# A change to a kernel

A Trainium2 kernel in raw Bass. Each change is traced through the code before it is run; then its result is given, and at the end why.

## The inputs

From the reference program:

~~~python
D_MODEL = 1024
BATCH = 1
SEQ = 512
DEPTH = 2
CTX_LEN = 256
GRID_W = 64
HEAD_DIM = 64
N_GROUPS = 4
GROUP_HEADS = D_MODEL // (N_GROUPS * HEAD_DIM)
GW = GROUP_HEADS * HEAD_DIM
D_MIX = N_GROUPS * GW
DIFF_HALF = HEAD_DIM // 2
Q_BLOCK = 128
ROPE_BASE = 10000.0
DECAY_LORA = 64
ICLR_LORA = 64
GATE_LORA = 128
RWKV_GN_EPS = 64e-5
RWKV_COLS = 3 * GW + 2 * DECAY_LORA + 2 * ICLR_LORA + GATE_LORA
GDN_CONV = 3
GDN_CHUNK = 64
GDN_COLS = 4 * GW + 4 * GROUP_HEADS
WIN_H = 8
WIN_W = 16
ATTN_COLS = 3 * GW
IN_COLS = ATTN_COLS + RWKV_COLS + GDN_COLS + ATTN_COLS
PEER_HEADS = 8
PEER_KEYS = 128
PEER_EXPERTS = PEER_KEYS * PEER_KEYS
PEER_QDIM = 256
PEER_HALF = PEER_QDIM // 2
PEER_TOPK = 16
PEER_BLOCK = 128
DN_ALPHA = (2 * DEPTH) ** 0.25
DN_BETA = (8 * DEPTH) ** -0.25
LN_EPS = 1e-5
kernel_name = 'hybrid_diffusion_parallel_groups_peer'
F32 = jnp.float32
~~~

The reference program's inputs, by name, type and shape:

~~~text
x: float32 [1, 512, 1024]
c: float32 [1, 1024]
ctx: float32 [1, 256, 1024]
c_ctx: float32 [1024]
w_ada: float32 [2, 1024, 6144]
b_ada: float32 [2, 6144]
w_in: float32 [2, 1024, 3728]
w_out: float32 [2, 1024, 1024]
ln_mix_g: float32 [2, 1024]
ln_mix_b: float32 [2, 1024]
ln_ffn_g: float32 [2, 1024]
ln_ffn_b: float32 [2, 1024]
diff_lam: float32 [2, 4, 32]
diff_norm_g: float32 [2, 64]
rwkv_mu: float32 [2, 2, 1152]
rwkv_w0: float32 [2, 2, 256]
rwkv_w2: float32 [2, 2, 64, 256]
rwkv_a0: float32 [2, 2, 256]
rwkv_a2: float32 [2, 2, 64, 256]
rwkv_g2: float32 [2, 128, 256]
rwkv_kk: float32 [2, 256]
rwkv_ka: float32 [2, 256]
rwkv_rk: float32 [2, 4, 64]
rwkv_ln_g: float32 [2, 256]
rwkv_ln_b: float32 [2, 256]
gdn_conv: float32 [2, 3, 768]
gdn_a_log: float32 [2, 2, 4]
gdn_dt_bias: float32 [2, 2, 4]
gdn_norm_g: float32 [2, 64]
nat_rpb: float32 [2, 4, 15, 31]
peer_wq: float32 [2, 1024, 2048]
peer_keys: float32 [2, 8, 2, 128, 128]
peer_u: float32 [2, 16384, 1024]
peer_v: float32 [2, 16384, 1024]
~~~

## The kernel

This version passes the check below. Parts that the changes do not touch are left out, as marked.

~~~python
from contextlib import ExitStack, contextmanager
import numpy as np
import concourse.bass as bass
import concourse.mybir as mybir
F32 = mybir.dt.float32
U32 = mybir.dt.uint32
ALU = mybir.AluOpType
ACT = mybir.ActivationFunctionType
X = mybir.AxisListType.X
P = 128
D = 1024
SEQ = 512
CTX = 256
TOK = CTX + SEQ
TILES = TOK // P
CTX_TILES = CTX // P
DEPTH = 2
GRID_W = 64
HD = 64
HEADS = 4
GW = HEADS * HD
# ... lines 22 to 31 left out
KT = D // P
SCAN_CHUNKS = [(COL_B + n * 439, min(439, COL_D - COL_B - n * 439)) for n in range(5)]
# ... lines 34 to 36 left out
C = 64
# ... lines 38 to 40 left out
PH, PK, TOPK = 8, 128, 16
EXPERTS = PK * PK
SLOTS = PH * TOPK
# ... lines 44 to 52 left out
    same = (i[:, None] // C) == (i[None, :] // C)
# ... lines 54 to 57 left out
    both = lambda m: np.stack([m.T, m])
# ... lines 59 to 67 left out
    for part, pos in ((0, t // GRID_W), (1, t % GRID_W)):
        ang = pos.astype(np.float32)[:, None] * inv
        for half in (0, 1):
# ... lines 71 to 92 left out
def stage(nc, *names, pool_dmas=False):
    with ExitStack() as es:
        sems = [es.enter_context(nc.semaphore(n)) for n in names]
# ... lines 96 to 118 left out
    def link(ins):
        count[0] += 1
        ins.then_inc(sem, 1)
        eng.wait_ge(sem, count[0])
        return ins
# ... lines 124 to 140 left out
    act.activation(spare, x, ACT.Square, bias=mv[:, 1:2], accum_out=mv[:, 2:3]).then_inc(squared, 1)
# ... lines 142 to 164 left out
        row = es.enter_context(sbuf(nc, 0, "ada_rows", [P, rounds, 256]))
        ps = es.enter_context(psum(nc, 0, "ada_ps", [P, rounds, 512]))
# ... lines 167 to 215 left out
        sb = lambda n, sh: es.enter_context(sbuf(nc, l, n, sh))
# ... lines 217 to 223 left out
        sb = lambda n, sh: es.enter_context(sbuf(nc, l, "qk_" + n, sh))
# ... lines 225 to 227 left out
        ps = es.enter_context(psum(nc, l, "qk_ps", [P, 2, 2, 4, P]))
        pairs = lambda x: x.rearrange("p (h g two e) -> p h g two e", h=8, two=2, e=8)
# ... lines 230 to 296 left out
def attend_stage(nc, l, t, s, b, consts):
    tiles = list(range(CTX_TILES, TILES)) + (list(range(CTX_TILES)) if l + 1 < DEPTH else [])
    pairs = [(i, h) for i in tiles for h in range(HEADS)]
# ... lines 300 to 306 left out
    with ExitStack() as es:
        sb = lambda n, sh: es.enter_context(sbuf(nc, l, "at_" + n, sh))
# ... lines 309 to 317 left out
        ps = es.enter_context(psum(nc, l, "at_ps", [P, 8, 512]))
# ... lines 319 to 321 left out
        TURN, OUT = 6, 7
        with stage(nc, "scoreA_done", "scoreD_done", "expA_done", "expD_done", "maxA_ready", "maxD_ready", "probsA_ready", "probsD_ready", "bias0_in", "bias1_in",
# ... lines 324 to 390 left out
            def _(pe):
                def score_A(x):
# ... lines 393 to 395 left out
                    for c0 in range(0, keys_of(x), 512):
                        c1 = min(keys_of(x), c0 + 512)
                        for u in range(2):
                            at = 64 * (h % 2) + 32 * u
                            mm = pe.matmul(slotsA[:, u, c0:c1], b["qA"][at:at + 32, h // 2, i * P:(i + 1) * P], b["kA"][at:at + 32, h // 2, c0:c1], start=True, stop=True)
                            if c1 == keys_of(x):
                                mm.then_inc(scoreA_done, 1)
                def score_D(x):
# ... lines 404 to 407 left out
                    for c0 in range(0, keys_of(x), 512):
                        c1 = min(keys_of(x), c0 + 512)
                        mm = pe.matmul(slotD[:, c0:c1], b["qD"][at:at + 64, h // 2, i * P:(i + 1) * P], b["kD"][at:at + 64, h // 2, c0:c1], start=True, stop=True)
# ... lines 411 to 420 left out
                def weigh(x, g):
# ... lines 422 to 427 left out
                    for kt in range(nk):
                        mm = pe.matmul(ps[:, OUT, g * GW + h * HD:g * GW + (h + 1) * HD], pt[:, kt, :], v[:, kt, h * HD:(h + 1) * HD], start=(kt == 0), stop=(kt == nk - 1))
                    mm.then_inc(av_done, 1)
                def ada_round(m):
# ... lines 432 to 434 left out
                    for k in range(KT):
                        for g in range(4):
                            mm = pe.matmul(ada_out[32 * g:32 * g + 32], cond[:, k, :], aw[:, m % 2, k, g * 256:(g + 1) * 256], start=(k == 0), stop=(k == KT - 1))
# ... lines 438 to 597 left out
AS_ROWS = ({1: 0, 2: 1, 4: 2}, {5: 0, 6: 1})
# ... lines 599 to 610 left out
    first, end = col, col + wide
# ... lines 612 to 644 left out
    parts, at = {}, 0
# ... lines 646 to 655 left out
def inflow_stage(nc, l, t, s, opening, consts):
# ... lines 657 to 671 left out
    def needed(i):
        last = 1 if i < CTX_TILES else min(i + 1, TILES - 1)
        return max([order_of[r] for r in products if jobs[r][0] == "scan" and jobs[r][1] <= last], default=-1)
    with ExitStack() as es:
        sb = lambda n, sh: es.enter_context(sbuf(nc, l, "pp_" + n, sh))
# ... lines 677 to 694 left out
        ps = es.enter_context(psum(nc, l, "pp_ps", [P, 8, 512]))
        RING_AT, TURN, RAW_W, RAW_A, GSUMS = 4, 0, 1, 2, 3
# ... lines 697 to 706 left out
        with stage(nc, *names, pool_dmas=True) as (block, *sems):
# ... lines 708 to 732 left out
            def _(sp):
# ... lines 734 to 743 left out
                def load_weights(n):
                    if n >= 2:
                        sp.wait_ge(ring_done, last_of[load_before(n)] + 1)
                    col, wide = loads[n]
                    sp.dma_start(w[places[n]][:, :, 0:wide], wv[:, :, col:col + wide]).then_inc(w_in[places[n]], 16)
                def load_tile(i):
                    last = needed(i)
# ... lines 751 to 756 left out
                    rows = lambda shift: slice(p_row(i) + shift, p_row(i) + shift + P)
# ... lines 758 to 824 left out
            def _(pe):
                def turn(r):
                    i, half = jobs[r][1:]
# ... lines 828 to 832 left out
                def product(r):
                    i, n, load = jobs[r][1:]
                    lo, hi = read_columns(l, i, *chunk_of(jobs[r]))
# ... lines 836 to 840 left out
                    for k in range(KT):
                        mm = pe.matmul(ps[:, RING_AT + r % 4, lo:hi], uT[:, k, i * P:(i + 1) * P], w[places[load]][:, k, lo:hi], start=(k == 0), stop=(k == KT - 1))
# ... lines 843 to 867 left out
                def sum_decays(i):
                    pe.wait_ge(gates_ready, 2 * i + 1)
                    for d in range(2):
                        mm = pe.matmul(ps[:, RAW_W, d * GW:(d + 1) * GW], consts["sums"][:, d, :], sg[:, d], start=True, stop=True)
# ... lines 872 to 888 left out
            def _(act):
# ... lines 890 to 893 left out
                def keep(r):
                    act.wait_ge(ring_done, r + 1)
                    if jobs[r][0] == "norm":
                        i, half = jobs[r][1:]
                        if half == 0 and i == first_of[kind_of(i)]:
                            act.wait_ge((mod0_in, mod1_in)[kind_of(i)], 32)
                        for k in range(4 * half, 4 * half + 4):
                            by = mod[:, kind_of(i), :, k:k + 1]
# ... lines 902 to 905 left out
                    col, wide = chunk_of(jobs[r])
                    lo, hi = read_columns(l, i, col, wide)
# ... lines 908 to 929 left out
                def sigmoids(i):
# ... lines 931 to 937 left out
                    act.activation(post[:, i % 2, 1], ps[:, TURN, 0:GW], ACT.Copy).then_inc(g_copied, 1)
# ... lines 939 to 942 left out
                def decays(i):
# ... lines 944 to 947 left out
                    act.activation(flat(e_in), ps[:, RAW_W, :], ACT.Exp, scale=DECAY).then_inc(exps_ready, 1)
                    act.activation(flat(e_neg), ps[:, RAW_W, :], ACT.Exp, scale=-DECAY).then_inc(exps_ready, 1)
                    act.activation(flat(e_ex), flat(ex), ACT.Exp, scale=DECAY).then_inc(exps_ready, 1)
                    act.wait_ge(sums_done, 2 * i + 2)
                    act.activation(flat(dec), ps[:, RAW_A, :], ACT.Exp, scale=DECAY).then_inc(exps_ready, 1)
# ... lines 953 to 982 left out
            def _(v):
# ... lines 984 to 991 left out
                def prepare(i):
# ... lines 993 to 1062 left out
                    for d in range(2):
# ... lines 1064 to 1066 left out
                        last = v.tensor_tensor(to_turn(turn_out, d, 3), halves_of(e_in[:, d]), halves_of(r), ALU.mult)
# ... lines 1068 to 1078 left out
                    for d in range(2):
# ... lines 1080 to 1085 left out
                        for n, (src, by) in ((5, (gk, egap)), (6, (gval, beta))):
                            last = v.tensor_tensor(as_rows(gout, d, AS_ROWS[1][n]), heads_of(src), heads_bc(by[:, hs]), ALU.mult)
# ... lines 1088 to 1098 left out
SLOTS_IN = 4
# ... lines 1100 to 1113 left out
def load_factors(eng, s, i, rp, gp, y, landed):
    eng.dma_start(rp, s["rwpost"][i]).then_inc(landed, 16)
    eng.dma_start(gp, s["gdpost"][i]).then_inc(landed, 16)
    for col in (0, 3 * GW):
        eng.dma_start(y[:, col:col + GW], s["y"][i * P:(i + 1) * P, col:col + GW]).then_inc(landed, 16)
# ... lines 1119 to 1146 left out
def chunk_stage(nc, l, t, s, wq, w_first, lent, consts):
    first = mix_tiles(l)[0]
# ... lines 1149 to 1153 left out
    with ExitStack() as es:
        sb = lambda n, sh: es.enter_context(sbuf(nc, l, "ch_" + n, sh))
        near, joins, eye = sb("near", [P, 2, 2, C]), sb("joins", [P, 6, 2, C]), sb("eye", [P, C])
# ... lines 1157 to 1160 left out
        col = [sb(f"col{u}", [P, 2, 2, 2]) for u in range(SLOTS_IN)]
        dec_in = [sb(f"dec_in{u}", [P, N4]) for u in range(SLOTS_IN)]
        tp = [[sb(f"tp{k}_{u}", [P, N4, TURNED[k], C]) for u in range(3)] for k in range(2)]
        at = [sb(f"at{k}", [P, N4, C]) for k in range(2)]
# ... lines 1165 to 1169 left out
        diag, near_dd, all_dd = [sb(n, [P, N4, C]) for n in ("diag", "near_dd", "all_dd")]
# ... lines 1171 to 1173 left out
        ps = es.enter_context(psum(nc, l, "ch_ps", [P, 8, 2, N4, C]))
        G_BANKS, B_BANK, S_BANK, O_BANK = (0, 1, 2), (3, 4), (5, 6), 7
        half = lambda x, b: x[b * C:(b + 1) * C]
# ... lines 1177 to 1187 left out
        with stage(nc, *names, *[f"nat_in{u}" for u in range(SLOTS_IN)]) as (block, *sems):
# ... lines 1189 to 1202 left out
            def store_output(eng, c, k, b):
                n, back = kept.index(c), 11 - c if c < CTX_CHUNKS else 23 - c
                for d, place in ((0, c), (1, back)):
                    eng.dma_start(s["scan"][k, d, place].rearrange("t (a b e) -> b t a e", a=2, b=2)[b],
                                  half(oo[n % 2], b)[:, k, 2 * d:2 * d + 2]).then_inc(stored[n % 2], 16)
# ... lines 1208 to 1212 left out
            def _(sp):
                def load(c):
# ... lines 1215 to 1220 left out
                    for d, chunk in enumerate((c, 15 - c)):
                        sp.dma_start(col[u][:, :, d], s["gdcol"][chunk, d].rearrange("b t (w a) -> (b t) w a", w=2)).then_inc(nat_in[u], 16)
# ... lines 1223 to 1233 left out
                def load_first():
# ... lines 1235 to 1242 left out
                    last = 3 if first < CTX_TILES else used
                    for u in range(2):
                        sp.wait_ge(stored[u], 16 * 8 * len([c for n, c in enumerate(kept) if c <= last and n % 2 == u]))
# ... lines 1246 to 1292 left out
            def _(pe):
                of = lambda x: lambda n, b: half(x, b)[:, n, :]
                natural = lambda c, k, q: lambda n, b: half(by_rows(c, k, q), b)[:, n // 2, n % 2, :]
                rows = lambda c, k, q: lambda n, b: half(tp[k][c % 3], b)[:, n, q, :]
                def products(out, *terms):
                    for head in heads:
                        for i, (left, right) in enumerate(terms):
                            mm = pe.matmul(out(*head), left(*head), right(*head), start=(i == 0), stop=(i == len(terms) - 1))
                    return mm
                def output_term(j, left, right, first=False, last=False):
                    for n, b in heads:
                        mm = pe.matmul(of(ps[:, O_BANK, j])(n, b), left(n, b), right(n, b), start=(first and n == 0), stop=(last and n == N4 - 1))
                    return mm
                def differences(c):
                    pe.wait_ge(diag_ready, c + 1)
# ... lines 1308 to 1310 left out
                    pe.matmul(ps[:, G_BANKS[1], 0].rearrange("p n c -> p (n c)"), consts["sums"][:, 2, :],
                              diag[:].rearrange("p n c -> p (n c)"), start=True, stop=True).then_inc(dg_done, 1)
# ... lines 1313 to 1348 left out
                def right_side(c, k):
# ... lines 1350 to 1353 left out
                    if k == 0:
                        nat_here(pe, c)
                        pe.wait_ge(g_kept, 2 * c + 2)
                        products(of(ps[:, S_BANK[0], 0]), (rows(c, 0, 0), of(st[0])), (of(akt[c % 3]), natural(c, 0, 4))).then_inc(rhs_done, 1)
                    else:
                        products(of(ps[:, S_BANK[1], 0]), (rows(c, 1, 0), of(st[1]))).then_inc(rhs_done, 1)
                def state_output(c, n):
                    if c in kept:
# ... lines 1362 to 1365 left out
                        elif n == 1:
                            output_term(1, rows(c, 1, 4), of(st[1])).then_inc(so_done, 1)
# ... lines 1368 to 1379 left out
                def outputs(c):
                    if c in kept:
                        output_term(0, of(rkb[c % 3][:, 1]), of(nn[0]))
                        output_term(1, of(qk[c % 3]), of(nn[1]), last=True).then_inc(o_done, 1)
# ... lines 1384 to 1437 left out
            def _(act):
                def keep_xy(c, lev):
                    for k in range(2):
                        act.wait_ge(xy_done[k], STEPS * c + lev)
                        act.activation(my[k][:], ps[:, B_BANK[k], 0], ACT.Copy).then_inc(xy_ready[k], 1)
                def decays(c):
# ... lines 1444 to 1446 left out
                    act.activation(dec1[c % 3][:], col[c % SLOTS_IN][:, 1].rearrange("p d a -> p (d a)"), ACT.Exp).then_inc(dec_ready, 1)
                    act.wait_ge(du_ready, 2 * c + 1)
                    act.activation(near_dd[:], near_dd[:], ACT.Exp, scale=-1.0).then_inc(dd_ready, 1)
                    act.wait_ge(du_ready, 2 * c + 2)
                    act.activation(all_dd[:], all_dd[:], ACT.Exp).then_inc(dd_ready, 1)
                def keep_right(c):
                    act.wait_ge(rhs_done, 2 * c + 1)
                    act.activation(rhs[0][:], ps[:, S_BANK[0], 0], ACT.Copy).then_inc(rhs_ready[0], 1)
                def keep_solution(c):
                    act.wait_ge(n_done, 2 * c + 1)
                    act.activation(nn[0][:], ps[:, S_BANK[0], 0], ACT.Copy, scale=-1.0).then_inc(nn_ready[0], 1)
                def keep_outputs(c):
                    if c in kept:
# ... lines 1460 to 1463 left out
                        act.activation(oo[n % 2][:], ps[:, O_BANK], ACT.Copy).then_inc(o_ready, 1)
                load_untr(act, 0, 1)
                for b in range(2):
                    act.dma_start(half(eye, b), t["k_ident"][b * C:(b + 1) * C, b * C:(b + 1) * C]).then_inc(masks_in, 16)
# ... lines 1468 to 1495 left out
            def _(v):
# ... lines 1497 to 1507 left out
                def diagonal(c):
# ... lines 1509 to 1511 left out
                    v.tensor_tensor(diag[:], eye_s, gc(c), ALU.mult).then_inc(diag_ready, 1)
# ... lines 1513 to 1539 left out
                def mask_last(c):
                    v.wait_ge(g_done, 2 * c + 2)
                    for j in range(2):
                        ins = v.tensor_tensor(by_pair(rkb[c % 3][:, j]), by_pair(ps[:, G_BANKS[2], j]), over_pairs(near[:, 1]), ALU.mult)
                        if j == 0:
                            link(ins)
                    ins.then_inc(g_kept, 1)
# ... lines 1547 to 1641 left out
def outflow_stage(nc, l, t, s, b, w_first, w_rest, wq, lent, consts):
    tiles = mix_tiles(l)
# ... lines 1644 to 1647 left out
    with ExitStack() as es:
        sb = lambda n, sh: es.enter_context(sbuf(nc, l, "mx_" + n, sh))
        g, bb, gate = sb("g", [P, D]), sb("b", [P, D]), lent[:, 1, 2 * D:3 * D]
# ... lines 1651 to 1657 left out
        spare = b["sc"][:].rearrange("p a b -> p (a b)")[:, 0:D]
        ps = es.enter_context(psum(nc, l, "mx_ps", [P, 8, 512]))
# ... lines 1660 to 1663 left out
        with stage(nc, *names, *ROUTE_SEMS) as (block, *sems):
# ... lines 1665 to 1670 left out
            def _(sp):
# ... lines 1672 to 1685 left out
                def load_gate(j):
                    if j == 0 or changes(j):
                        if j:
                            sp.wait_ge(z_ready, j)
                        sp.dma_start(gate[:], over_rows(s["mods"][l][kind_of(tiles[j]), 2 * D:3 * D])).then_inc(gate_in, 16)
# ... lines 1691 to 1704 left out
                sp.dma_start(b["mod"][:], over_rows(s["mods"][l][kind_of(tiles[0]), 3 * D:5 * D]).rearrange("p (a n) -> p a n", a=2)).then_inc(r["q"]["mod_in"], 16)
# ... lines 1706 to 1724 left out
            def _(pe):
# ... lines 1726 to 1734 left out
                def mix(j):
# ... lines 1736 to 1738 left out
                    for k in range(KT):
                        if j == 0 and k >= 2 and k % 2 == 0:
                            pe.wait_ge(w_in[k // 2], 16)
                        for h in range(2):
                            mm = pe.matmul(ps[:, mix_bank(j) + h, :], yT[j % 2][:, k, :], w(k)[:, h * 512:(h + 1) * 512], start=(k == 0), stop=(k == KT - 1))
                    mm.then_inc(mix_done, 1)
# ... lines 1745 to 1760 left out
            def _(act):
# ... lines 1762 to 1774 left out
                def turned_y(j):
                    if j >= 2:
                        act.wait_ge(mix_done, j - 1)
                    for h in range(2):
                        act.wait_ge(turn_done, 2 * j + h + 1)
                        act.activation(yT[j % 2][:, 4 * h:4 * h + 4, :].rearrange("p k n -> p (k n)"), ps[:, 4 + h], ACT.Copy).then_inc(yT_ready, 1)
# ... lines 1781 to 1811 left out
            def _(v):
# ... lines 1813 to 1876 left out
                else:
# ... lines 1878 to 1880 left out
                    post_first(2)
                    route_steps(8, 11)
                    post_last(2)
                    route_steps(11, 14)
                    post_first(3)
                    route_steps(14, 15)
# ... lines 1887 to 1892 stand in the diff
    link(v.max(vals[:, 0:8], src))
    link(v.max_index(inds[:, 0:8], vals[:, 0:8], src))
    link(v.match_replace(out=spare, in_to_replace=vals[:, 0:8], in_values=src, imm_value=-3e38))
    link(v.max(vals[:, 8:16], spare))
    link(v.max_index(inds[:, 8:16], vals[:, 8:16], spare))
ROUTE_SEMS = ["tb_in", "mod_in", "mod_free", "var_ready", "std_ready", "tb_ready", "tr_done", "tbT_ready", "q_done", "q_ready",
# ... lines 1899 to 1904 stand in the diff
    b = {"keys": sb("keys", [P, PH * 2 * PK]), "tb": [sb(f"tb{u}", [P, D]) for u in range(2)], "mod": sb("mod", [P, 2, D]),
         "slot": [sb(f"slot{u}", [P, SLOTS], U32) for u in range(3)], "gates": [sb(f"gates{u}", [P, SLOTS]) for u in range(2)],
         "iota": sb("iota", [P, TOPK]), "tbT": sb("tbT", [P, KT, P]), "qT": sb("qT", [P, 2, 4, P]), "sc": sb("sc", [P, NS, PK]),
         "sc2": sb("sc2", [P, TOPK * TOPK]), "stats": sb("stats", [P, 2, 6]), "mv": sb("mv", [P, 8]),
         "top": sb("top", [P, NS, TOPK]), "topi": sb("topi", [P, NS, TOPK], U32), "topf": sb("topf", [P, NS, TOPK]),
         "best": sb("best", [P, PH, TOPK]), "pos": sb("pos", [P, PH, TOPK], U32),
# ... lines 1911 to 1916 stand in the diff
    pe.wait_ge(q["tb_ready"], n + 1)
    if n:
        pe.wait_ge(q["q_ready"], 4 * n)
    for h in range(2):
        for k in range(4):
            kk = 4 * h + k
            tr = pe.transpose(ps[:, r["tr_banks"][h], k * P:(k + 1) * P], b["tb"][p % 2][:, kk * P:(kk + 1) * P], r["consts"]["ident"][:])
        tr.then_inc(q["tr_done"], 1)
def route_query(pe, r, p, hp):
    b, q, ps, n, banks = r["b"], r["q"], r["ps"], p - r["first"], r["q_banks"]
# ... lines 1927 to 1931 left out
    for k in range(KT):
        mm = pe.matmul(ps[:, banks[g % len(banks)], x * P:(x + 1) * P], r["wq"][:, k, hp * P:(hp + 1) * P], b["tbT"][:, k, :], start=(k == 0), stop=(k == KT - 1))
    if x == 3:
        mm.then_inc(q["q_done"], 1)
# ... lines 1936 to 1938 left out
def route_scores(pe, r, p, g):
    b, q, ps, n, banks = r["b"], r["q"], r["ps"], p - r["first"], r["s_banks"]
# ... lines 1941 to 1943 left out
    for x in range(4):
        hp = 4 * g + x
        mm = pe.matmul(ps[:, banks[g % len(banks)], x * P:(x + 1) * P], b["qT"][:, g % 2, x, :], b["keys"][:, hp * PK:(hp + 1) * PK], start=True, stop=True)
    mm.then_inc(q["s_done"], 1)
# ... lines 1948 to 1951 left out
def route_turned(act, r, p, h):
    b, q, n = r["b"], r["q"], p - r["first"]
    act.wait_ge(q["tr_done"], 2 * n + h + 1)
    act.activation(b["tbT"][:, 4 * h:4 * h + 4, :].rearrange("p k n -> p (k n)"), r["ps"][:, r["tr_banks"][h]], ACT.Copy).then_inc(q["tbT_ready"], 1)
def route_keep_queries(act, r, p, g):
# ... lines 1957 to 1960 left out
    act.activation(b["qT"][:, g % 2].rearrange("p k n -> p (k n)"), r["ps"][:, banks[g % len(banks)]], ACT.Copy).then_inc(q["q_ready"], 1)
def route_keep_scores(act, r, p, g):
# ... lines 1963 to 1966 left out
    act.activation(b["sc"][:, 4 * g:4 * g + 4, :].rearrange("p k n -> p (k n)"), r["ps"][:, banks[g % len(banks)]], ACT.Copy).then_inc(q["s_ready"], 1)
def route_exps(act, r, p, heads=slice(0, PH), ready="gap_ready", done="exp_ready", n=None):
    b, q = r["b"], r["q"]
    act.wait_ge(q[ready], p - r["first"] + 1 if n is None else n)
    act.activation(b["ex"][:, heads], b["best"][:, heads], ACT.Exp).then_inc(q[done], 1)
# ... lines 1972 to 1984 left out
    v.sem_inc(q["tb_ready"], 1)
    v.sem_inc(q["mod_free"], 1)
def route_search(v, link, r, hp):
    b = r["b"]
    top16(v, link, b["sc"][:, hp, :], b["sc2"][:, 0:PK], b["top"][:, hp, :], b["topi"][:, hp, :])
def route_pair(v, link, r, hs):
# ... lines 1991 to 2009 stand in the diff
    nh = hs.stop - hs.start
    cand, posf = b["cand"], b["posf"]
    eq = cand[:, hs].rearrange("p h k n -> p (h k) n")
    flat = lambda z: z.rearrange("p h k -> p (h k)")
    if step == 0:
        link(v.tensor_tensor(eq, flat(posf[:, x, hs]).unsqueeze(2).to_broadcast([P, nh * TOPK, TOPK]),
                             b["iota"][:].unsqueeze(1).to_broadcast([P, nh * TOPK, TOPK]), ALU.is_equal))
    elif step == 1:
        halves = b["topf"][:].rearrange("p (h two) k -> p h two k", two=2)[:, hs, x]
        link(v.tensor_tensor(cand[:, hs], cand[:, hs], halves.unsqueeze(2).to_broadcast([P, nh, TOPK, TOPK]), ALU.mult))
    else:
        link(v.tensor_reduce(flat((b["i0"], b["i1"])[x][:, hs]), eq, X, ALU.add))
def route_finish(v, link, r, p, hs, slot_ready, exp_ready, n):
    b = r["b"]
    i0, i1, ex, r8 = [b[x] for x in ("i0", "i1", "ex", "r8")]
    cols = slice(hs.start * TOPK, hs.stop * TOPK)
    link(v.scalar_tensor_tensor(i0[:, hs], i0[:, hs], float(PK), i1[:, hs], ALU.mult, ALU.add))
    link(v.tensor_scalar(i0[:, hs], i0[:, hs], r["consts"]["layer"][:, 2:3], None, ALU.add))
# ... lines 2028 to 2032 left out
    link(v.tensor_tensor(b["gates"][p % 2][:, cols].rearrange("p (h k) -> p h k", h=hs.stop - hs.start), ex[:, hs],
                         r8[:, 1, hs].unsqueeze(2).to_broadcast([P, hs.stop - hs.start, TOPK]), ALU.mult))
def route_step(v, link, r, p, n):
    q, m, hs = r["q"], p - r["first"], slice(0, PH)
# ... lines 2037 to 2051 left out
def route_part_step(v, link, r, hs, n, scores_kept, slot_ready, exps):
    q, nh = r["q"], hs.stop - hs.start
# ... lines 2054 to 2084 left out
def ahead_pace(l, j, c):
    lo, hi = read_columns(l, j, *SCAN_CHUNKS[c])
    return 1 if hi - lo < 256 else 2
def ahead_steps(l, first):
    places = {name: {} for name in ("norm_first", "root", "norm_last", "turn", "keep_turned", "product", "keep_product")}
    for j in range(AHEAD_TILES):
        at = first + AHEAD_NORMS[j]
        places["norm_first"][at - 12], places["root"][at - 11], places["norm_last"][at - 9] = j, j, j
        for half in range(2):
            places["turn"][at - 7 + 2 * half], places["keep_turned"][at - 6 + 2 * half] = (j, half), (j, half)
    at = first + AHEAD_NORMS[0]
    for n, (j, c) in enumerate(AHEAD_PRODUCTS):
# ... lines 2097 to 2102 left out
def peer_stage(nc, l, t, s, b, wq, place, lent, consts, out):
    tiles = mix_tiles(l)
    NT = len(tiles)
    N = NT * SLOTS
    kind = lambda p: tiles[p] < CTX_TILES
    changes = lambda p: p > 0 and kind(p) != kind(p - 1)
    loads = lambda p: sum(changes(x) for x in range(1, p + 1))
    with ExitStack() as es:
# ... lines 2111 to 2124 stand in the diff
        chunks_ahead = 1 + max(c for _, c in AHEAD_PRODUCTS)
        next_loads = projection_order(l + 1)[1][:2] if going_on else []
        views = opening_views(wq[:].rearrange("p k n -> p (k n)"))
        uT, win, hn, kept_out, amod, astats, amv = [views[n] for n in ("uT", "w", "h", "o", "mod", "stats", "mv")]
        names = ["const_in", "dots_done", "pe_used", "gelu_done", "w_ready", "diag_ready", "res_in", "gate_in", "y_var", "y_std", "z_ready", "stored"]
        with stage(nc, *names, *[f"row_in{k}" for k in range(RING)], *ROUTE_SEMS, *AHEAD_SEMS, pool_dmas=True) as (block, *sems):
            const_in, dots_done, pe_used, gelu_done, w_ready, diag_ready, res_in, gate_in, y_var, y_std, z_ready, stored = sems[:12]
            row_in, rs = sems[12:12 + RING], sems[12 + RING:]
            (ahead_h0, ahead_h1, ahead_mod, ahead_w0, ahead_w1, ahead_var, ahead_std, ahead_u, ahead_turned, ahead_kept,
             ahead_done, ahead_out, ahead_gone0, ahead_gone1, ahead_next) = sems[12 + RING + len(ROUTE_SEMS):]
# ... lines 2135 to 2143 left out
            def row_here(eng, n):
                eng.wait_ge(row_in[n % RING], 16 * (n // RING + 1))
            @block.gpsimd
            def _(pool):
                for n in range(N):
                    if n % SLOTS == 0 and n:
                        pool.wait_ge(slot_ready, n // SLOTS)
# ... lines 2151 to 2157 left out
                    gather_row(pool, t["peer_uv"], ring_row(n), slot[n // SLOTS % 3][:, k:k + 1]).then_inc(row_in[n % RING], 16)
                pool.wait_ge(pe_used, N)
            @block.sync
            def _(sp):
                def route_loads(p):
                    if p >= 2:
                        sp.wait_ge(tb_ready, p - 1)
                        sp.wait_ge(dots_done, SLOTS * (p - 1))
                    sp.dma_start(tb[p % 2][:], s["h"][tiles[p]]).then_inc(tb_in, 16)
                    if changes(p):
                        if p >= 2:
                            sp.wait_ge(mod_free, p - 1)
                        sp.dma_start(mod[:], over_rows(s["mods"][l][kind_of(tiles[p]), 3 * D:5 * D]).rearrange("p (a n) -> p a n", a=2)).then_inc(mod_in, 16)
                def post_loads(p):
# ... lines 2172 to 2174 left out
                    if p == 0 or changes(p):
                        sp.dma_start(gate[:], over_rows(s["mods"][l][kind_of(tiles[p]), 5 * D:6 * D])).then_inc(gate_in, 16)
# ... lines 2177 to 2184 left out
                def load_columns(place, chunk, landed):
                    col, wide = chunk
                    sp.dma_start(win[place][:, :, 0:wide], t["w_in"][l + 1].rearrange("(k p) n -> p k n", p=P)[:, :, col:col + wide]).then_inc(landed, 16)
# ... lines 2188 to 2196 left out
                for p in range(NT):
# ... lines 2198 to 2202 left out
                    if going_on and p == NT - 2:
                        sp.wait_ge(q_s_ready, routed)
                        ahead_load(0)
                        for kind in range(2):
                            for a in range(2):
                                sp.dma_start(amod[:, kind, a], s["mods"][l + 1][kind, a * D:(a + 1) * D].rearrange("(k p) -> p k", p=P),
# ... lines 2209 to 2228 left out
                sp.wait_ge(stored, 16 * NT)
            @block.tensor
            def _(pe):
                def weigh(n):
                    p, k = n // SLOTS, n % SLOTS
                    if k == 0 and p >= 2:
                        pe.wait_ge(z_ready, p - 1)
# ... lines 2236 to 2243 stand in the diff
                    if j % 4 == 0 and g >= 2:
                        pe.wait_ge(half_q_kept, g - 1)
                    for kt in range(KT):
                        mm = pe.matmul(ps[:, g % 2, j % 4 * P:(j % 4 + 1) * P], wq[:, kt, hp * P:(hp + 1) * P], b["tbT"][:, kt, :], start=(kt == 0), stop=(kt == KT - 1))
                    if j % 4 == 3:
                        mm.then_inc(half_q_done, 1)
                def part_scores(g):
# ... lines 2251 to 2253 left out
                    for x in range(4):
                        hp = 4 * (OUT_GROUPS + g) + x
                        mm = pe.matmul(ps[:, 2 + g % 2, x * P:(x + 1) * P], b["qT"][:, g % 2, x, :], b["keys"][:, hp * PK:(hp + 1) * PK], start=True, stop=True)
                    mm.then_inc(half_s_done, 1)
                def ahead_turn(j, half):
# ... lines 2259 to 2261 left out
                    else:
                        pe.wait_ge(ahead_kept, 2 * (j - 1) + half + 1)
                    for x in range(4):
                        at = (4 * half + x) * P
                        tr = pe.transpose(ps[:, half, x * P:(x + 1) * P], hn[j % 2][:, at:at + P], consts["ident"][:])
                    tr.then_inc(ahead_turned, 1)
                def ahead_product(n, kt):
                    j, c = AHEAD_PRODUCTS[n]
                    lo, hi = read_columns(l + 1, j, *SCAN_CHUNKS[c])
# ... lines 2271 to 2275 left out
                    mm = pe.matmul(ps[:, 2 + n % 2, lo:hi], uT[:, kt, j * P:(j + 1) * P], win[c % 2][:, kt, lo:hi], start=(kt == 0), stop=(kt == KT - 1))
                    if kt == KT - 1:
                        mm.then_inc(ahead_done, 1)
# ... lines 2279 to 2301 left out
            def _(act):
# ... lines 2303 to 2305 left out
                def weight(n):
                    p, k = n // SLOTS, n % SLOTS
                    col = slice(k, k + 1)
                    act.wait_ge(dots_done, n + 1)
                    act.activation(wts[p % 2][:, col], raw[p % 2][:, col], ACT.Gelu).then_inc(gelu_done, 1)
                    act.wait_ge(gelu_done, n + 1)
                    act.activation(wts[p % 2][:, col], wts[p % 2][:, col], ACT.Copy, scale=gates[p % 2][:, col]).then_inc(w_ready, 1)
# ... lines 2313 to 2319 stand in the diff
                        act.wait_ge(half_s_done, g - 1)
                    act.activation(b["qT"][:, g % 2].rearrange("p k n -> p (k n)"), ps[:, g % 2], ACT.Copy).then_inc(half_q_kept, 1)
                def part_keep_scores(g):
                    first = 4 * (OUT_GROUPS + g)
                    act.wait_ge(half_s_done, g + 1)
                    act.activation(b["sc"][:, first:first + 4, :].rearrange("p k n -> p (k n)"), ps[:, 2 + g % 2], ACT.Copy).then_inc(half_s_kept, 1)
                def ahead_keep_turned(j, half):
                    act.wait_ge(ahead_turned, 2 * j + half + 1)
                    act.wait_ge(ahead_mod, 64)
                    for kt in range(4 * half, 4 * half + 4):
                        by = amod[:, kind_of(j), :, kt:kt + 1]
                        kept = act.activation(uT[:, kt, j * P:(j + 1) * P], ps[:, half, (kt % 4) * P:(kt % 4 + 1) * P], ACT.Identity, bias=by[:, 0], scale=by[:, 1])
                    kept.then_inc(ahead_kept, 1)
                def ahead_keep(n):
                    j, c = AHEAD_PRODUCTS[n]
                    col, wide = SCAN_CHUNKS[c]
                    lo, hi = read_columns(l + 1, j, col, wide)
# ... lines 2337 to 2339 left out
                    act.activation(kept_out[n % 2][:, lo:hi], ps[:, 2 + n % 2, lo:hi], ACT.Copy).then_inc(ahead_out, 1)
                    act.wait_ge(ahead_out, n + 1)
                    act.dma_start(s["p"][p_row(j):p_row(j) + P, col + lo:col + hi], kept_out[n % 2][:, lo:hi]).then_inc(ahead_gone[n % 2], 16)
                for step in range(N):
                    p, k = step // SLOTS, step % SLOTS
# ... lines 2345 to 2377 left out
            def _(v):
                link = chained(v, dve_step)
                def dot(n):
                    p, k = n // SLOTS, n % SLOTS
                    row = ring_row(n)[:, 0:D]
                    row_here(v, n)
                    v.scalar_tensor_tensor(row, row, 1.0, tb[p % 2][:], ALU.mult, ALU.mult, accum_out=raw[p % 2][:, k:k + 1]).then_inc(dots_done, 1)
                def post(p, part):
# ... lines 2386 to 2392 stand in the diff
                    elif part == 2:
                        ln_first(v, link, z, ystats, ymv, y_var)
                    elif part == 3:
                        ln_last(v, link, z[:], z[:], ymv, y_std, p + 1)
                    elif part == 4:
                        if p == 0:
                            v.wait_ge(const_in, 32)
# ... lines 2400 to 2408 left out
                for step in range(N):
                    p, k = step // SLOTS, step % SLOTS
# ... lines 2411 to 2432 left out
def build(nc, t, out):
    with ExitStack() as es:
        dram = lambda n, s: nc.dram_tensor(n, s, F32, kind="Internal").ap()
        s = {
            "cond": dram("cond_dram", (P, KT, 32)),
            "h": dram("h_dram", (TILES + 1, P, D)),
            "mods": [dram(f"mods{l}_dram", (2, 6 * D)) for l in range(DEPTH)],
            "p": dram("p_dram", (TOK + 4, IN_COLS)),
            "y": dram("y_dram", (TOK, D)),
# ... lines 2442 to 2446 left out
            "gdt": dram("gdt_dram", (CHUNKS, 2, 2 * HEADS, C, TURNED[1] * HALF_HD)),
            "gdcol": dram("gdcol_dram", (2 * TILES * 2, 2, 2, C, HEADS)),
            "gdpost": dram("gdpost_dram", (TILES, P, GW)),
            "scan": dram("scan_dram", (2, 2, 24, C, GW)),
        }
        consts = {}
# ... lines 2453 to 2460 stand in the diff
                       *[(s["p"][row:row + 1, :], t["k_zero"]) for row in (0, CTX + 1, CTX + 2, TOK + 3)],
                       *[(layer[:, l, :], t["k_layer"][l]) for l in range(DEPTH)]]
        ada_stage(nc, t, s, consts, once)
        opening, of_layer = None, ExitStack()
        for l in range(DEPTH):
            consts["layer"] = layer[:, l, :]
            if opening is None:
                with sbuf(nc, l, "pp_opening", [P, KT * PH * 2 * P]) as own:
# ... lines 2469 to 2474 left out
            wq = of_layer.enter_context(sbuf(nc, l, "peer_wq", [P, KT, PH * 2 * P]))
            opening = wq[:].rearrange("p k n -> p (k n)")
            with sbuf(nc, l, "lent", [P, 2, LENT]) as lent, ExitStack() as kept:
                place = kept.enter_context(sbuf(nc, l, "first_place", [P, 2 * D]))
                w_first = place[:].rearrange("p (k n) -> p k n", k=2)
                chunk_stage(nc, l, t, s, wq, w_first, lent, consts)
                b = route_buffers(nc, l, kept)
                with sbuf(nc, l, "mix_w", [P, KT - 2, D]) as w_rest:
                    outflow_stage(nc, l, t, s, b, w_first, w_rest, wq, lent, consts)
                peer_stage(nc, l, t, s, b, wq, place, lent, consts, out)
# ... lines 2485 to 2518 left out
~~~

## The check

Each version is built for the chip and then run in the instruction-level simulator with its race detector on. The run must end, and the outputs must be finite and agree with the reference within bounds. A version can fail by a data race, a semaphore race, a deadlock, NaN or inf, wrong values, a read of memory that it has not written, or a refusal by the build. The simulator fills memory that was never written with NaN and refuses most reads of bytes that still belong to an earlier tile.

## Change 1, to the kernel above

~~~diff
--- before.py
+++ after.py
@@ -1887,6 +1887,7 @@
                     post_last(3)
 RING = 8
 DIAGS = 8
+HALF = P // 2
 def gather_row(pool, table, dst, index):
     return pool.indirect_dma_start(dst, None, table, bass.IndirectOffsetOnAxis(ap=index, axis=0))
 def top16(v, link, src, spare, vals, inds):
@@ -1899,6 +1900,9 @@
               "s_done", "s_ready", "gap_ready", "exp_ready", "slot_ready", "half_gap", "half_exp", "half_slot",
               "half_q_done", "half_q_kept", "half_s_done", "half_s_kept", "dve_step"]
 ROUTE_STEPS = 33
+CAND_ROWS = ((0, 4, TOPK), (4, TOPK, 4))
+CAND_AT = (0, 4 * TOPK)
+CANDS = 4 * TOPK + 4 * (TOPK - 4)
 def route_buffers(nc, l, es):
     NS = 2 * PH
     sb = lambda n, sh, dt=F32: es.enter_context(sbuf(nc, l, "ro_" + n, sh, dt))
@@ -1911,6 +1915,7 @@
          "half": sb("half", [P, PH, TOPK], U32), "posf": sb("posf", [P, 2, PH, TOPK]), "i0": sb("i0", [P, PH, TOPK]), "i1": sb("i1", [P, PH, TOPK]),
          "ex": sb("ex", [P, PH, TOPK]), "r8": sb("r8", [P, 2, PH])}
     b["cand"] = b["sc"][:].rearrange("p a b -> p (a b)").rearrange("p (h k n) -> p h k n", h=PH, k=TOPK)
+    b["pairs"] = b["sc"][:].rearrange("p a b -> p (a b)").rearrange("p (h n) -> p h n", h=PH)
     return b
 def route_turn(pe, r, p):
     b, q, ps, n = r["b"], r["q"], r["ps"], p - r["first"]
@@ -1991,19 +1996,29 @@
     b = r["b"]
     nh = hs.stop - hs.start
     halves = b["top"][:].rearrange("p (h two) k -> p h two k", two=2)[:, hs]
-    link(v.tensor_tensor(b["cand"][:, hs], halves[:, :, 0].unsqueeze(3).to_broadcast([P, nh, TOPK, TOPK]),
-                         halves[:, :, 1].unsqueeze(2).to_broadcast([P, nh, TOPK, TOPK]), ALU.add))
+    for n, (first, last, wide) in enumerate(CAND_ROWS):
+        rows, at = last - first, CAND_AT[n]
+        ins = v.tensor_tensor(b["pairs"][:, hs, at:at + rows * wide].rearrange("p h (k n) -> p h k n", k=rows),
+                              halves[:, :, 0, first:last].unsqueeze(3).to_broadcast([P, nh, rows, wide]),
+                              halves[:, :, 1, 0:wide].unsqueeze(2).to_broadcast([P, nh, rows, wide]), ALU.add)
+    link(ins)
 def route_best(v, link, r, h):
     b = r["b"]
-    top16(v, link, b["cand"][:, h].rearrange("p a b -> p (a b)"), b["sc2"][:], b["best"][:, h, :], b["pos"][:, h, :])
+    top16(v, link, b["pairs"][:, h, 0:CANDS], b["sc2"][:, 0:CANDS], b["best"][:, h, :], b["pos"][:, h, :])
 def route_gaps(v, link, r, hs, gap_ready):
     b = r["b"]
     best, pos, posf, half, r8 = [b[x] for x in ("best", "pos", "posf", "half", "r8")]
     link(v.tensor_copy(r8[:, 0, hs], best[:, hs, 0]))
     v.tensor_tensor(best[:, hs], best[:, hs], r8[:, 0, hs].unsqueeze(2).to_broadcast([P, hs.stop - hs.start, TOPK]), ALU.subtract).then_inc(gap_ready, 1)
-    for x, (op, by) in enumerate(((ALU.logical_shift_right, 4), (ALU.bitwise_and, 15))):
-        link(v.tensor_scalar(half[:, hs], pos[:, hs], by, None, op))
-        link(v.tensor_copy(posf[:, x, hs], half[:, hs]))
+    first, second, spare = posf[:, 0, hs], posf[:, 1, hs], b["i1"][:, hs]
+    for x, by in ((first, 4), (second, 2)):
+        link(v.tensor_scalar(half[:, hs], pos[:, hs], by, None, ALU.logical_shift_right))
+        link(v.tensor_copy(x, half[:, hs]))
+    link(v.scalar_tensor_tensor(first, second, -12.0, first, ALU.add, ALU.max))
+    link(v.tensor_copy(second, pos[:, hs]))
+    link(v.tensor_scalar(spare, first, -4.0, -48.0, ALU.mult, ALU.add))
+    link(v.scalar_tensor_tensor(spare, first, -16.0, spare, ALU.mult, ALU.max))
+    link(v.tensor_tensor(second, second, spare, ALU.add))
     link(v.tensor_copy(b["topf"][:, 2 * hs.start:2 * hs.stop], b["topi"][:, 2 * hs.start:2 * hs.stop]))
 def route_extract(v, link, r, hs, n):
     b, x, step = r["b"], n // 3, n % 3
@@ -2111,14 +2126,14 @@
         sb = lambda n, sh, dt=F32: es.enter_context(sbuf(nc, l, "pe_" + n, sh, dt))
         g, bb = lent[:, 1, 0:D], lent[:, 1, D:2 * D]
         z, y, gate = [lent[:, 0, n * D:(n + 1) * D] for n in range(3)]
-        ring, diag = sb("ring", [P, RING - 1, 2 * D]), lent[:, 1, 2 * D:3 * D].rearrange("p (n m) -> p n m", n=DIAGS)
+        ring, diag = sb("ring", [P, RING - 1, 2 * D]), lent[:, 1, 2 * D:2 * D + DIAGS * HALF].rearrange("p (n m) -> p n m", n=DIAGS)
         ring_row = lambda n: ring[:, n % RING - 1, :] if n % RING else place[:]
         tb, mod, slot, gates = b["tb"], b["mod"], b["slot"], b["gates"]
         raw, wts = [[sb(f"{n}{u}", [P, SLOTS]) for u in range(2)] for n in ("raw", "wts")]
         ystats, ymv = sb("ystats", [P, 2, 6]), sb("ymv", [P, 8])
         ps = es.enter_context(psum(nc, l, "pe_ps", [P, 8, 512]))
         y_bank = lambda p: 4 + 2 * (p % 2)
-        y_of = lambda p: ps[:, y_bank(p):y_bank(p) + 2].rearrange("p a b -> p (a b)")
+        lower, upper = slice(0, HALF), slice(HALF, P)
         going_on = l + 1 < DEPTH
         early = ahead_steps(l + 1, (NT - 2) * SLOTS + AHEAD_FROM) if going_on else {name: {} for name in ahead_steps(1, 0)}
         last_with = lambda c: max(n for n, (_, m) in enumerate(AHEAD_PRODUCTS) if m == c)
@@ -2236,8 +2251,9 @@
                     pe.wait_ge(diag_ready, n + 1)
                     row_here(pe, n)
                     for c in range(2):
-                        mm = pe.matmul(ps[:, y_bank(p) + c, :], diag[:, n % DIAGS, :], ring_row(n)[:, D + c * 512:D + (c + 1) * 512],
-                                       start=(k == 0), stop=(k == SLOTS - 1))
+                        for rows, to in ((lower, (lower, upper)[c]), (upper, (upper, lower)[c])):
+                            mm = pe.matmul(ps[to, y_bank(p) + c, :], diag[rows, n % DIAGS, :], ring_row(n)[rows, D + c * 512:D + (c + 1) * 512],
+                                           start=(k == 0), stop=(k == SLOTS - 1))
                     mm.then_inc(pe_used, 1)
                 def part_query(j):
                     g, hp = j // 4, 4 * OUT_GROUPS + j
@@ -2313,7 +2329,7 @@
                     act.wait_ge(w_ready, n + 1)
                     if n >= DIAGS:
                         act.wait_ge(pe_used, n - DIAGS + 1)
-                    act.activation(diag[:, n % DIAGS, :], consts["ident"][:], ACT.Copy, scale=wts[p % 2][:, col]).then_inc(diag_ready, 1)
+                    act.activation(diag[:, n % DIAGS, :], consts["eye"][:], ACT.Copy, scale=wts[p % 2][:, col]).then_inc(diag_ready, 1)
                 def part_keep_queries(g):
                     act.wait_ge(half_q_done, g + 1)
                     if g >= 2:
@@ -2386,7 +2402,10 @@
                     if part == 0:
                         v.wait_ge(pe_used, SLOTS * (p + 1))
                         v.wait_ge(gate_in, 16 * (1 + loads(p)))
-                        link(v.tensor_tensor(y[:], y_of(p), gate[:], ALU.mult))
+                        v.tensor_tensor(y[:, 0:512], ps[:, y_bank(p), :], gate[:, 0:512], ALU.mult)
+                        for rows, held in ((lower, upper), (upper, lower)):
+                            last = v.tensor_tensor(y[rows, 512:D], ps[held, y_bank(p) + 1, :], gate[held, 512:D], ALU.mult)
+                        link(last)
                     elif part == 1:
                         v.wait_ge(res_in, 16 * (p + 1))
                         link(v.scalar_tensor_tensor(z[:], z[:], ALPHA, y[:], ALU.mult, ALU.add))
@@ -2453,8 +2472,9 @@
         for name, key in (("ident", "k_ident"), ("sums", "k_sums"), ("rows", "k_rows")):
             ap = t[key]
             consts[name] = es.enter_context(nc.sbuf_tensor("c_" + name, list(ap.shape), F32))
+        consts["eye"] = es.enter_context(nc.sbuf_tensor("c_eye", [P, HALF], F32))
         layer = es.enter_context(nc.sbuf_tensor("c_layer", [P, DEPTH, 4], F32))
-        once = [(consts["ident"][:], t["k_ident"]), (consts["sums"][:], t["k_sums"]), (consts["rows"][:], t["k_rows"]),
+        once = [(consts["ident"][:], t["k_ident"]), *[(consts["eye"][lo:lo + HALF], t["k_ident"][lo:lo + HALF, lo:lo + HALF]) for lo in (0, HALF)], (consts["sums"][:], t["k_sums"]), (consts["rows"][:], t["k_rows"]),
                        (s["h"][0:CTX_TILES].rearrange("i p n -> (i p) n"), t["ctx"]),
                        (s["h"][CTX_TILES:TILES].rearrange("i p n -> (i p) n"), t["x"]),
                        (s["h"][TILES], t["x"][0:P]),
~~~

### Trace

1. The diff, hunk by hunk.
- `HALF = P // 2` gives 64.
- `CAND_ROWS`, `CAND_AT`, `CANDS`: candidate layout of 64 + 48 = 112 columns.
- `b["pairs"]`: a new view of `sc`, [P, 8, 256].
- `route_pair`: two adds in place of one. `route_best`: searches 112 columns, with `sc2[:, 0:CANDS]` as spare.
- `route_gaps`: new decoding of `pos` into `posf`, with `i1` as scratch.
- `peer_stage`: `diag` becomes [P, 8, 64] in `lent`. `lower` and `upper` replace `y_of`.
- `weigh`: four 64x64 matmuls per row instead of two. ACT builds `diag` from `consts["eye"]`.
- `post` part 0: three multiplies replace one.
- `build`: adds `c_eye` [P, 64] and two DMAs in `once`.

2. Does 112 columns hold every possible winner? With both lists sorted, pair (i, j) is dominated by (i+1)(j+1)-1 others, so it can be needed only if (i+1)(j+1) <= 16. For i = 4 this gives j <= 2, and larger i gives less. Rows 0..3 keep 16 columns and rows 4..15 keep 4, so nothing needed is lost. `CANDS` = 64 + 4*12 = 112 agrees with the writes at 0:64 and 64:112.

3. Aliasing of `pairs` on `sc`. Head h owns columns 256h..256h+255, the same bytes as `cand[:, h]` and as score rows 2h and 2h+1. Columns 112..255 of a head are not read by `top16`, since both `src` and `spare` are 112 wide. `route_extract` step 0 writes the whole `cand[:, hs]` with `is_equal` before step 1 reads it. No stale column is consumed.

4. Only the second add in `route_pair` is linked. Could `v.max` see a first block still in flight? The adds write disjoint columns and both read `top`, so there is no hazard between them. `link(ins)` makes DVE wait for the second one's completion. The Trainium skill's VectorE page says a same-engine read-after-write needs a semaphore or one intervening DVE op, and its TensorE page calls DVE a strict FIFO. For the first block, both the intervening add and that wait stand before `v.max`.

5. Decoding, by hand.
- pos 0: first = 0, second = 0, max(-12, 0) = 0. Scratch is max(0, -48) = 0, so j = 0.
- pos 63: shift 4 gives 3, shift 2 gives 15, max(3, 3) = 3. Scratch is max(-48, -60) = -48, so j = 15.
- pos 48: max(0, 3) = 3, j = 0.
- pos 64: max(4, 4) = 4. Scratch is max(-64, -64), so j = 0.
- pos 83: shift 4 gives 5, shift 2 gives 20, so i = 8. Scratch is max(-128, -80) = -80, so j = 3. The layout gives q = 19, i = 4 + 4, j = 3.
- pos 111: 27 - 12 = 15. Scratch is -108, so j = 3.
All values are small integers, exact in fp32. Each dependent step is linked, the u32 shift still goes through `half`, and the copy of `pos` converts as the copy of `half` did.

6. Is `i1` free as scratch? The printed users are `route_extract`, which rewrites it whole for `hs`, and `route_finish`, which reads it, both on DVE and linked. The first `tensor_scalar` writes it before the next reads it. Closed by `link(v.tensor_scalar(spare, first, -4.0, -48.0, ALU.mult, ALU.add))`.

7. `diag`: 8 * 64 = 512 columns inside the former 1024. `n % DIAGS` for n = 0, 7, 8 gives slots 0, 7, 0. The wait `pe_used >= n - DIAGS + 1` is 1 at n = 8, met only after row 0's last matmul. `eye` holds a 64x64 identity in each partition half, so `diag[rows]` is a 64x64 diagonal of that half's weights.

8. The four matmuls at n = 0 (p = 0, banks 4 and 5). c = 0: rows 0-63 to partitions 0-63 of bank 4, rows 64-127 to 64-127. c = 1: rows 0-63 to partitions 64-127 of bank 5, rows 64-127 to 0-63. K = M = 64, N = 512 fp32, exactly one bank, starts at 0 or 64: legal tile positions.

9. Can two row tiles collide in one bank? The Trainium skill's PSUM page quotes AWS that different row tiles may not access one bank at the same time, while its measured TensorE collision is for one bank x quadrant. Here each bank x quadrant is always fed by one row tile: bank 4 quadrants 0,1 by rows 0-63 and quadrants 2,3 by rows 64-127; bank 5 the reverse, for every n. `chunk_stage` runs the diagonal form: `products` sends half b to half b of one bank. The anti-diagonal form differs only in the column tile. A stricter bank rule would leave this a residual risk.

10. Accumulation. At k = 0 each of the four has start set. The zero region is bank x quadrants written, so `upper`'s start does not clear `lower`'s bits. For k = 1..127 each adds on set bits. At p = 1 banks 6 and 7 are used; p = 2 returns to 4 and 5 after `z_ready >= 1`. `mm.then_inc(pe_used, 1)` sits on the fourth matmul, and matmuls complete in program order, so the ring row and `diag` slot are released after all four.

11. `post` part 0. Columns 0:512 come straight from the first bank. For rows = `lower`, held = `upper`: input PSUM 64-127, gate 64-127, output `y` 0-63. That undoes the crossing in step 8. `gate` is a row broadcast, so `gate[held]` equals `gate[rows]`. One PSUM and one SBUF input, so the two-SBUF-input quadrant hang does not apply. The output quadrant differs from the input's, which the skill treats only as a start condition (held). PSUM reads follow `pe_used >= 128(p+1)`. The three writes are disjoint, and `link(last)` precedes part 1's read.

12. `eye` loading: two [64, 64] DMAs, together covering all 128 partitions and 64 columns. Whether `ada_stage` counts `once` by length stands in left-out lines.

13. Space in `peer_stage`, bytes per partition. wq 65536; lent at least 24576; place 8192; route buffers 51920; ring 57344; raw and wts 2048; ystats and ymv 80. That makes 209696. Constants: ident 512, sums at least 1536, layer 32, eye 256, giving 212032 plus `rows`. Against about 208 KiB, about 800 bytes remain for `rows`, whose shape is not printed. A 512-byte table fits; a 1024-byte one would have fitted before and not now. The printed lines do not settle this.

14. Weighing. Decoding, dominance, tile pairing, bits and releases all close. The riskiest new access is the crossed write into bank `y_bank(p) + 1`, closed by `for rows, held in ((lower, upper), (upper, lower))`. What remains open is 256 bytes of SBUF near the limit and the unseen count over `once`. The forecast is a pass, with a build refusal for space as the main alternative.

Verdict before the run: it passes the check (chance of passing: 76 in 100).

### Result

The version passed the check. It also gave the right result on a Trainium2 chip.

## Why change 1 passed

A near version failed with a data race:

~~~text
PsumBankConflict: PSUM bank conflict (core 0): PE WRITE(pe_ps0) and the earlier PE WRITE(pe_ps0) both use PSUM bank 4, partitions 32-63, and nothing orders them: the earlier instruction is PE instruction #5498 and engine PE is only synchronized with PE instructions through #5496. PSUM collision: two Tensor Engine matmuls from different row tiles (stationary operands at SBUF partitions 32 and 0, tiling mode 32x32) write the same PSUM bank quadrant (partitions 32-63 and 32-63) without ordering. The PE array runs different row tiles of one tiling mode concurrently; on trn2 this is NRT error 1004 (PSUM_COLLISION) at 4 or more fp32 columns per matmul and silently wrong sums at 1-2 columns.
[cut]
~~~

From that version to this one (the hunks that bear on the fault; 4 others are left out):

~~~diff
--- before.py
+++ after.py
@@ -1888,5 +1888,5 @@
 RING = 8
 DIAGS = 8
-PART = P // 4
+HALF = P // 2
 def gather_row(pool, table, dst, index):
     return pool.indirect_dma_start(dst, None, table, bass.IndirectOffsetOnAxis(ap=index, axis=0))
@@ -2113,5 +2127,5 @@
         g, bb = lent[:, 1, 0:D], lent[:, 1, D:2 * D]
         z, y, gate = [lent[:, 0, n * D:(n + 1) * D] for n in range(3)]
-        ring, diag = sb("ring", [P, RING - 1, 2 * D]), lent[:, 1, 2 * D:2 * D + DIAGS * PART].rearrange("p (n m) -> p n m", n=DIAGS)
+        ring, diag = sb("ring", [P, RING - 1, 2 * D]), lent[:, 1, 2 * D:2 * D + DIAGS * HALF].rearrange("p (n m) -> p n m", n=DIAGS)
         ring_row = lambda n: ring[:, n % RING - 1, :] if n % RING else place[:]
         tb, mod, slot, gates = b["tb"], b["mod"], b["slot"], b["gates"]
@@ -2120,6 +2134,5 @@
         ps = es.enter_context(psum(nc, l, "pe_ps", [P, 8, 512]))
         y_bank = lambda p: 4 + 2 * (p % 2)
-        strip = lambda i: slice(i % 4 * PART, i % 4 * PART + PART)
-        quarter = lambda a: slice(a * 256, (a + 1) * 256)
+        lower, upper = slice(0, HALF), slice(HALF, P)
         going_on = l + 1 < DEPTH
         early = ahead_steps(l + 1, (NT - 2) * SLOTS + AHEAD_FROM) if going_on else {name: {} for name in ahead_steps(1, 0)}
@@ -2238,8 +2251,8 @@
                     pe.wait_ge(diag_ready, n + 1)
                     row_here(pe, n)
-                    for a in range(4):
-                        for i in range(4):
-                            mm = pe.matmul(ps[strip(i + a), y_bank(p) + a // 2, quarter(a % 2)], diag[strip(i), n % DIAGS, :], ring_row(n)[strip(i), D + a * 256:D + (a + 1) * 256],
-                                           start=(k == 0 and a % 2 == 0), stop=(k == SLOTS - 1))
+                    for c in range(2):
+                        for rows, to in ((lower, (lower, upper)[c]), (upper, (upper, lower)[c])):
+                            mm = pe.matmul(ps[to, y_bank(p) + c, :], diag[rows, n % DIAGS, :], ring_row(n)[rows, D + c * 512:D + (c + 1) * 512],
+                                           start=(k == 0), stop=(k == SLOTS - 1))
                     mm.then_inc(pe_used, 1)
                 def part_query(j):
@@ -2390,8 +2403,7 @@
                         v.wait_ge(pe_used, SLOTS * (p + 1))
                         v.wait_ge(gate_in, 16 * (1 + loads(p)))
-                        v.tensor_tensor(y[:, quarter(0)], ps[:, y_bank(p), quarter(0)], gate[:, quarter(0)], ALU.mult)
-                        for a in range(1, 4):
-                            for i in range(4):
-                                last = v.tensor_tensor(y[strip(i), quarter(a)], ps[strip(i + a), y_bank(p) + a // 2, quarter(a % 2)], gate[strip(i + a), quarter(a)], ALU.mult)
+                        v.tensor_tensor(y[:, 0:512], ps[:, y_bank(p), :], gate[:, 0:512], ALU.mult)
+                        for rows, held in ((lower, upper), (upper, lower)):
+                            last = v.tensor_tensor(y[rows, 512:D], ps[held, y_bank(p) + 1, :], gate[held, 512:D], ALU.mult)
                         link(last)
                     elif part == 1:
@@ -2461,7 +2473,7 @@
             ap = t[key]
             consts[name] = es.enter_context(nc.sbuf_tensor("c_" + name, list(ap.shape), F32))
-        consts["eye"] = es.enter_context(nc.sbuf_tensor("c_eye", [P, PART], F32))
+        consts["eye"] = es.enter_context(nc.sbuf_tensor("c_eye", [P, HALF], F32))
         layer = es.enter_context(nc.sbuf_tensor("c_layer", [P, DEPTH, 4], F32))
-        once = [(consts["ident"][:], t["k_ident"]), *[(consts["eye"][lo:lo + PART], t["k_ident"][lo:lo + PART, lo:lo + PART]) for lo in range(0, P, PART)], (consts["sums"][:], t["k_sums"]), (consts["rows"][:], t["k_rows"]),
+        once = [(consts["ident"][:], t["k_ident"]), *[(consts["eye"][lo:lo + HALF], t["k_ident"][lo:lo + HALF, lo:lo + HALF]) for lo in (0, HALF)], (consts["sums"][:], t["k_sums"]), (consts["rows"][:], t["k_rows"]),
                        (s["h"][0:CTX_TILES].rearrange("i p n -> (i p) n"), t["ctx"]),
                        (s["h"][CTX_TILES:TILES].rearrange("i p n -> (i p) n"), t["x"]),
~~~

The riskiest place is `weigh`, where two row tiles write the same PSUM bank. What keeps it right is `for rows, to in ((lower, (lower, upper)[c]), (upper, (upper, lower)[c]))` with `ps[to, y_bank(p) + c, :]`. In bank 4, rows 0-63 always reach partitions 0-63 and rows 64-127 always reach 64-127. In bank 5 the two are crossed. No bank quadrant ever has two row tiles, so their concurrent matmuls need no wait.

The near version wrote `ps[strip(i + a), y_bank(p) + a // 2, quarter(a % 2)]`. Both a = 0 and a = 1 land in bank 4. a = 0, i = 1 sends rows 32-63 to partitions 32-63, and a = 1, i = 0 sends rows 0-31 to the same partitions. The message names stationary partitions 32 and 0, bank 4, partitions 32-63, which fits this pair; which trip of n it was is only likely. Disjoint columns did not help. The rule, in the message and in the skill's PSUM page, goes by bank and quadrant.

The other half is `post`, where `y[rows, 512:D], ps[held, y_bank(p) + 1, :]` undoes the crossing. The candidate decode gives exact small integers, and 112 columns hold every pair with (i+1)(j+1) <= 16.

The trace in hindsight. The forecast was right. Step 9 decided it, by counting row tiles per bank and quadrant. Step 11 is false in "The output quadrant differs from the input's, which the skill treats only as a start condition": `held(X)` compares each input's quadrant with R and the output's with W, from earlier instructions, not output with input. The byte sums of step 13 recount to 209696 and 212032. The result settles its doubt (`rows` fitted), the count over `once` in step 12, and the stricter whole-bank reading in step 9, for the checker and for the chip run. Steps 12 and 13 rested on left-out lines, as did step 10's reuse of banks 4 and 5, since the increment of `z_ready` is not printed.

To carry over. When a matmul is split into row and column tiles that run together, list for each PSUM bank and 32-partition quadrant which row tiles of one tiling mode write it over the whole loop; more than one without a wait or an explicit drain between them collides, even at disjoint columns. Then check that the reader undoes any crossing of partitions.
